# A change to a kernel

A Trainium2 kernel in raw Bass. Each change is traced through the code before it is run; then its result is given, and at the end why.

## The inputs

From the reference program:

~~~python
D_MODEL = 1024
BATCH = 1
SEQ = 512
DEPTH = 2
F32 = jnp.float32
GRID_W = 64
CTX_LEN = 256
N_EVEN = (DEPTH + 1) // 2
N_ODD = DEPTH // 2
DEEPNORM_ALPHA = (2.0 * DEPTH) ** 0.25
DEEPNORM_BETA = (8.0 * DEPTH) ** -0.25
N_MOD = 6
EPS = 1e-6
GDN_HEADS = 4
GDN_DK = 128
GDN_DV = 128
GDN_CONV = 5
GDN_CHUNK = 64
MLA_HEADS = 4
MLA_Q_LORA = 256
MLA_KV_LORA = 256
MLA_NOPE = 128
MLA_ROPE = 64
MLA_DV = 128
Q_BLOCK = 128
ROPE_THETA = 10000.0
NA_HEADS = 8
NA_DH = 64
NA_KH = 8
NA_KW = 16
HG_HEADS = 4
HG_DK = 128
HG_DV = 128
HG_CHUNK = 64
N_EXPERTS = 16
EXPERT_FF = 1024
EC_CAPACITY = 2
GDN_QKV = GDN_HEADS * (2 * GDN_DK + GDN_DV)
EVEN_SPLITS = (GDN_QKV, GDN_HEADS * GDN_DV, 4 * GDN_HEADS, MLA_Q_LORA, MLA_KV_LORA, MLA_ROPE)
EVEN_IN = GDN_QKV + GDN_HEADS * GDN_DV + 4 * GDN_HEADS + MLA_Q_LORA + MLA_KV_LORA + MLA_ROPE
EVEN_MIX = GDN_HEADS * GDN_DV + MLA_HEADS * MLA_DV
NA_QKV = 3 * NA_HEADS * NA_DH
ODD_MIX = NA_HEADS * NA_DH + HG_HEADS * HG_DV
~~~

The reference program's inputs, by name, type and shape:

~~~text
x: float32 [1, 512, 1024]
c: float32 [1, 1024]
ctx: float32 [1, 256, 1024]
c_ctx: float32 [1024]
w_mod: float32 [2, 1024, 6144]
b_mod: float32 [2, 6144]
ln_g: float32 [2, 2, 1024]
ln_b: float32 [2, 2, 1024]
even_w_in: float32 [1, 1024, 2640]
gdn_conv: float32 [1, 5, 1536]
gdn_a_log: float32 [1, 2, 4]
gdn_dt_bias: float32 [1, 2, 4]
gdn_norm: float32 [1, 128]
mla_q_norm: float32 [1, 256]
mla_kv_norm: float32 [1, 256]
mla_w_uq: float32 [1, 256, 768]
mla_w_ukv: float32 [1, 256, 1024]
even_w_out: float32 [1, 1024, 1024]
odd_w_in: float32 [1, 1024, 4096]
na_rpb: float32 [1, 8, 15, 31]
hg_lb: float32 [1, 2, 512]
hg_norm: float32 [1, 128]
odd_w_out: float32 [1, 1024, 1024]
moe_router: float32 [2, 1024, 16]
moe_w_gate: float32 [2, 16, 1024, 1024]
moe_w_up: float32 [2, 16, 1024, 1024]
moe_w_down: float32 [2, 16, 1024, 1024]
~~~

## The kernel

This version passes the check below. Parts that the changes do not touch are left out, as marked.

~~~python
import math
from contextlib import ExitStack
import numpy as np
import concourse.bass as bass
from concourse import mybir
F32 = mybir.dt.float32
I32 = mybir.dt.int32
ALU = mybir.AluOpType
ACT = mybir.ActivationFunctionType
AX = mybir.AxisListType
P = 128
D = 1024
KB = D // P
S_LAT, S_CTX = 512, 256
TOK = S_LAT + S_CTX
NT = TOK // P
CT = S_CTX // P
LT = S_LAT // P
H = 4
HW = H * P
# ... lines 21 to 25 left out
ROPE = 64
GRID = 64
ROWS = S_LAT // GRID
NA_H, NA_D = 8, 64
NA_KH, NA_KW = 8, 16
NE = 16
FF = 1024
CAP_L = 2 * S_LAT // NE
CAP_C = 2 * S_CTX // NE
NEG = -1e30
LEVELS = 7
CW = 256
# ... lines 38 to 44 left out
NA_SCALE = NA_D ** -0.5
def shape_constants():
    i = np.arange(P)
    r, c = i[:, None], i[None, :]
    parts = {"ident": r == c, "ones": np.ones((P, P)),
             "incl0": r <= c, "incl1": r >= c}
# ... lines 51 to 65 left out
    half = ROPE // 4
    inv = 10000.0 ** (-np.arange(half, dtype=np.float32) / half)
    t = np.arange(S_LAT)
    ang = np.concatenate([np.tile((t // GRID)[None] * inv[:, None], (2, 1)),
                          np.tile((t % GRID)[None] * inv[:, None], (2, 1))])
    parts["rope_cos"] = np.tile(np.cos(ang), (2, 1))
    parts["rope_sin"] = np.tile(np.sin(ang), (2, 1))
# ... lines 73 to 78 left out
    where, cols, at = {}, [], 0
# ... lines 80 to 87 left out
def program(nc, t, upto=None, dumps=()):
    es = ExitStack()
    with es:
# ... lines 91 to 93 left out
        def sem(name):
            sem_count[0] += 1
            return es.enter_context(nc.semaphore(name))
        ring = sb("ring", RING * KB * CW)
        X = sb("X", NT * D)[:, :].rearrange("p (t d) -> p t d", t=NT)
        cst = sb("cst", RESIDENT)
        small = sb("small", 2080)
        ARENA = 28700
        arena = sb("arena", ARENA)
        bank = [es.enter_context(nc.psum_tensor(f"bank{i}", [P, 512], F32)) for i in range(8)]
# ... lines 104 to 106 left out
        def A(at, *dims):
            n = int(np.prod(dims))
            assert at + n <= ARENA, (at, dims)
            v = arena[:, at:at + n]
            if len(dims) == 2:
                v = v.rearrange("p (a b) -> p a b", a=dims[0])
            if len(dims) == 3:
                v = v.rearrange("p (a b c) -> p a b c", a=dims[0], b=dims[1])
            return v
# ... lines 116 to 133 left out
        ident, ones = C("ident"), C("ones")
        MC = SM(DEPTH, NMOD * KB, 2)
        BMC = SM(DEPTH, NMOD * KB)
# ... lines 137 to 141 left out
        LB, OML, LBX = COLS[:, 24:32], COLS[:, 32:40], COLS[:, 40:48]
# ... lines 143 to 155 left out
        class Chain:
# ... lines 157 to 162 left out
            def settle(self):
                if self.n:
                    self.e.wait_ge(self.s, self.n)
            def then(self, ins):
                self(ins)
                self.settle()
        dv, ac, po = Chain(dve_step, nc.vector), Chain(act_step, nc.scalar), Chain(pool_step, nc.gpsimd)
        chunks = []
# ... lines 171 to 173 left out
        n_chunks = [0]
# ... lines 175 to 178 left out
        def slot(idx, k=KB, n=CW):
            s = idx % RING
            return ring[:, s * KB * CW:s * KB * CW + k * n].rearrange("p (k n) -> p k n", k=k)
# ... lines 182 to 188 left out
        def phase(name, pe=None, act=None, dve=None, pool=None):
            phases.append((name, pe, act, dve, pool))
            chunks_until.append(n_chunks[0])
        calls = {}
        def base(name, n):
            b = calls.get(name, 0)
            calls[name] = b + n
            return b
        def start(mod):
            n_load = [0]
            def pe():
                nc.tensor.wait_ge(silu_c, 1)
                mod.pe_rows(range(KB))
                mod.pe_turn()
# ... lines 203 to 233 left out
            def dve():
                nc.vector.memset(ROUT, 0.0)
                nc.vector.memset(CPAD, 0.0)
                nc.vector.drain().then_inc(pad_zero, 1)
# ... lines 238 to 246 left out
        silu_c, lb_sub, lb_exp, pad_zero = sem("silu_c"), sem("lb_sub"), sem("lb_exp"), sem("pad_zero")
        first_loaded, consts_loaded = sem("first_loaded"), sem("consts_loaded")
        total_loads_at_start = 16 * 12
        mod_rows, mod_copy, mod_cols, mod_added = (sem(f"mod_{x}") for x in ("rows", "copy", "cols", "added"))
        class Modulation:
# ... lines 252 to 277 left out
            def act(self):
                nc.scalar.wait_ge(mod_rows, self.b + KB)
                nc.scalar.activation(self.copy, self.rows[:, :], ACT.Copy).then_inc(mod_copy, 1)
            def dve(self):
# ... lines 282 to 286 left out
                bias = BMC[:, l, c0:c0 + n].rearrange("p (g f a) -> p g f a", g=4, a=1).to_broadcast([P, 4, 4, 2])
# ... lines 288 to 292 left out
                nc.vector.drain().then_inc(mod_added, 1)
        tr_full_l, tr_full_c, tr_done_l, tr_done_c = (sem(f"tr_{x}") for x in ("full_l", "full_c", "done_l", "done_c"))
        def modulated_transpose(l, part_scale, part_shift, with_ctx=True):
            UT = A(0, KB, TOK)
# ... lines 297 to 313 left out
            def act():
                for k in range(KB):
                    nc.scalar.wait_ge(tr_full_l, b + k + 1)
                    nc.scalar.activation(UT[:, k, S_CTX:TOK], bank[k % 4][:, :], ACT.Identity,
                                         bias=MC[:, l, part_shift * KB + k, 0:1],
                                         scale=MC[:, l, part_scale * KB + k, 0:1]).then_inc(tr_done_l, 1)
            def dve():
                if with_ctx:
                    for k in range(KB):
                        nc.vector.wait_ge(tr_full_c, bc + k + 1)
                        nc.vector.tensor_scalar(UT[:, k, 0:S_CTX], bank[4 + k % 4][:, 0:S_CTX],
                                                MC[:, l, part_scale * KB + k, 1:2],
                                                MC[:, l, part_shift * KB + k, 1:2],
                                                ALU.mult, ALU.add).then_inc(tr_done_c, 1)
            phase(f"ut{l}_{part_scale}", pe=pe, act=act, dve=dve)
        pj_full, pj_act, pj_dve = sem("pj_full"), sem("pj_act"), sem("pj_dve")
        def project(name, jobs, pool=None, act_after=None):
# ... lines 331 to 334 left out
            def pe():
                for i, (idx, products, evacuate) in enumerate(jobs):
                    if i == 0 or jobs[i - 1][0] != idx:
                        wait_chunk(nc.tensor, idx)
                    if i >= 8:
                        nc.tensor.wait_ge((pj_act, pj_dve)[i % 2], (ba, bd)[i % 2] + (i - 8) // 2 + 1)
                    last = products(bank[i % 8])
                    last.then_inc(pj_full, 1)
            def act():
                for i in range(0, len(jobs), 2):
                    nc.scalar.wait_ge(pj_full, b + i + 1)
                    jobs[i][2](nc.scalar, bank[i % 8]).then_inc(pj_act, 1)
                    if act_after and i in act_after:
                        nc.scalar.wait_ge(pj_dve, bd + i // 2)
                        nc.scalar.wait_ge(pj_act, ba + i // 2)
                        act_after[i]()
            def dve():
                for i in range(1, len(jobs), 2):
                    nc.vector.wait_ge(pj_full, b + i + 1)
                    jobs[i][2](nc.vector, bank[i % 8]).then_inc(pj_dve, 1)
            phase(name, pe=pe, act=act, dve=dve, pool=pool)
        def evac(dst, rows=slice(0, P)):
            def go(eng, bk):
                src = bk[rows, 0:int(np.prod(dst.shape[1:]))]
# ... lines 359 to 364 stand in the diff
            for a, b_ in cols:
                def products(bk, a=a, b_=b_):
                    for k in range(kb):
                        mm = nc.tensor.matmul(bk[:, 0:b_ - a], lhs(k), rhs(k, a, b_), start=k == 0, stop=k == kb - 1)
                    return mm
                jobs.append((idx, products, evac(dst(a, b_))))
            return jobs
        ALL = [(0, 384), (384, TOK)]
        LAT = [(S_CTX, TOK)]
        def weights_to_features(src, width, dst, cols, at0=0):
            UT = A(0, KB, TOK)
            jobs = []
            for j in range(width // CW):
                idx = chunk(src[:, j * CW:(j + 1) * CW], KB, CW)
                for f in range(CW // P):
                    jobs += feature_jobs(idx, lambda k, idx=idx, f=f: slot(idx)[:, k, f * P:(f + 1) * P],
# ... lines 381 to 387 stand in the diff
                c0, c1 = j * CW, min(width, (j + 1) * CW)
                idx = chunk(src[:, c0:c1], KB, c1 - c0)
# ... lines 390 to 397 stand in the diff
        P34 = A(6144, 4, TOK)
        KR = A(9216, TOK)
        QN = A(9984, H, TOK)
        QR = A(13056, 2, TOK)
        KN = A(14592, H, TOK)
        VM = A(17664, NT, HW)
        MIXM = A(20736, H, TOK)
# ... lines 405 to 408 left out
        def mla_latents():
            w = t["even_w_in"]
            at = 3 * HW + HW + 16
            UT = A(0, KB, TOK)
            jobs = weights_to_features(w[:, at:at + 2 * CW], 2 * CW, lambda f, a, b: P34[:, f, a:b], ALL)
            idx = chunk(w[:, at + 2 * CW:at + 2 * CW + ROPE], KB, ROPE)
            for a, b_ in ALL:
                def products(bk, a=a, b_=b_):
                    for k in range(KB):
                        for rows in (slice(0, ROPE), slice(ROPE, P)):
                            mm = nc.tensor.matmul(bk[rows, 0:b_ - a], slot(idx, KB, ROPE)[:, k, :], UT[:, k, a:b_],
                                                  start=k == 0, stop=k == KB - 1)
# ... lines 421 to 427 stand in the diff
            def act():
                nc.scalar.wait_ge(consts_loaded, 16)
                nc.scalar.dma_start(ROPE_T, t["consts"][:, RESIDENT:RESIDENT + 1152]).then_inc(loaded, 16)
                for g in range(2):
                    if g:
                        nc.scalar.wait_ge(ms_sum, 2 * g)
                    nc.scalar.activation(SQ, P34[:, 2 * g:2 * g + 2, :], ACT.Square).then_inc(ms_sq, 1)
                    if g:
                        nc.scalar.wait_ge(ms_out, 2)
                    for n, (a, b_) in enumerate(ALL):
                        nc.scalar.wait_ge(ms_sum, 2 * g + n + 1)
                        ac.then(nc.scalar.activation(RN[:, a:b_], bank[2 * g + n][:, 0:b_ - a], ACT.Ln,
                                                     bias=C("eps"), scale=1.0 / (2 * P)))
                        nc.scalar.activation(RN[:, a:b_], RN[:, a:b_], ACT.Exp, scale=-0.5).then_inc(ms_rs, 1)
            def pe():
                for g in range(2):
                    nc.tensor.wait_ge(ms_sq, g + 1)
                    for n, (a, b_) in enumerate(ALL):
                        for k in range(2):
                            mm = nc.tensor.matmul(bank[2 * g + n][:, 0:b_ - a], ones, SQ[:, k, a:b_], start=k == 0, stop=k == 1)
                        mm.then_inc(ms_sum, 1)
            def dve():
                for g in range(2):
                    nc.vector.wait_ge(ms_rs, 2 * g + 2)
                    for k in range(2):
                        v = P34[:, 2 * g + k, :]
                        nc.vector.scalar_tensor_tensor(v, v, (GQ, GKV)[g][:, k:k + 1], RN, ALU.mult, ALU.mult).then_inc(ms_out, 1)
            phase("mla_norm", pe=pe, act=act, dve=dve)
        def mla_up():
            jobs = []
# ... lines 458 to 464 left out
            for j in range(2):
                for a, b_ in ALL:
                    def products(bk, j=j, a=a, b_=b_):
# ... lines 468 to 477 left out
            for tl in range(NT):
                def products(bk, tl=tl):
# ... lines 480 to 486 left out
        rp_full, lnc_loaded = sem("rp_full"), sem("lnc_loaded")
        LNR = A(28560, P)[0:4 * KB * DEPTH, :]
        def mla_rope():
            rows = [QR[:, 0, S_CTX:TOK], QR[:, 1, S_CTX:TOK], KR[:, S_CTX:TOK]]
            TMP = ROW[0][:, 0:512]
            def pe():
                nc.tensor.wait_ge(loaded, rope_loaded)
                for i, x in enumerate(rows):
                    nc.tensor.matmul(bank[i][:, :], R_SWAP, x, start=True, stop=True).then_inc(rp_full, 1)
            def dve():
                nc.vector.wait_ge(loaded, rope_loaded)
                for i, x in enumerate(rows):
                    nc.vector.wait_ge(rp_full, i + 1)
                    dv.settle()
                    dv.then(nc.vector.tensor_tensor(TMP, bank[i][:, :], R_SIN, ALU.mult))
                    dv.then(nc.vector.tensor_tensor(x, x, R_COS, ALU.mult))
                    dv.then(nc.vector.tensor_tensor(x, x, TMP, ALU.add))
            def act():
                for l in range(DEPTH):
                    for i, w in enumerate((t["ln_g"], t["ln_b"])):
                        r = 2 * KB * (2 * l + i)
                        nc.scalar.dma_start(LNR[r:r + 2 * KB, :], w[l].rearrange("j (k p) -> (j k) p", p=P)).then_inc(lnc_loaded, 16)
            phase("mla_rope", pe=pe, act=act, dve=dve)
        rope_loaded = total_loads_at_start + 16
        at_s, at_neg, at_exp, at_p, at_t, at_pt, at_o, at_oc = (
            sem(f"at_{x}") for x in ("scores", "negmax", "exp", "probs", "turned", "turned_copy", "out", "out_copy"))
        def attention(name, pairs, row, pt, scale, pool=None):
            np_ = len(pairs)
            b = base("at", 2 * np_)
            bp = b // 2
            MX = SMALL_ATT
            def score(e, n):
                return bank[2 * e + n]
            def turned_bank(g):
                return bank[4 + g // 4][:, (g % 4) * P:(g % 4 + 1) * P]
            def out_rows(p, e):
                o = pairs[p]["out"][e]
                return bank[7][o[0], o[1]]
            def segments(p):
                at, res = 0, []
                for n, keys in enumerate(pairs[p]["keys"]):
# ... lines 528 to 544 stand in the diff
                            if n == len(parts) - 1:
                                mm.then_inc(at_s, 1)
                def turn(p):
                    tiles = segments(p)[1] // P
                    for e in range(2):
                        nc.tensor.wait_ge(at_p, b + 2 * p + e + 1)
                        if p and not e:
                            nc.tensor.wait_ge(at_pt, bp + p)
                        for j in range(tiles):
                            mm = nc.tensor.transpose(turned_bank(tiles * e + j), row[2 * (p % 2) + e][:, j * P:(j + 1) * P], ident)
                    mm.then_inc(at_t, 1)
                def values(p):
                    tiles = segments(p)[1] // P
# ... lines 558 to 573 stand in the diff
                    if p + 1 < np_:
                        front(p + 1)
                    if p:
                        values(p - 1)
                    if p < np_:
                        turn(p)
            def act():
                def exps(p):
                    parts, total = segments(p)
                    for e in range(2):
# ... lines 584 to 605 stand in the diff
                    if p:
                        nc.scalar.wait_ge(at_o, bp + p)
                    for g in range(0, tiles, 4):
                        ins = nc.scalar.activation(pt[:, g:g + 4, :], bank[4 + g // 4][:, :], ACT.Copy)
# ... lines 610 to 617 stand in the diff
            def dve():
                def maxima(p):
                    parts, total = segments(p)
                    for e in range(2):
                        i = 2 * p + e
                        r, m = row[2 * (p % 2) + e], MX[:, 2 * (p % 2) + e, :]
# ... lines 624 to 652 stand in the diff
                def out(p):
                    nc.vector.wait_ge(at_o, bp + p + 1)
                    dst, src = pairs[p]["dst"]
                    nc.vector.tensor_copy(dst, src(bank[7])).then_inc(at_oc, 1)
                maxima(0)
                for p in range(np_ + 1):
                    if p < np_:
                        normed(p)
                    if p + 1 < np_:
                        maxima(p + 1)
# ... lines 663 to 669 stand in the diff
            for tl in range(NT):
                for hp in range(H // 2):
                    keys = [(0, S_CTX)] if tl < CT else [(0, 512), (512, TOK)]
                    q = slice(tl * P, (tl + 1) * P)
                    def main(bk, e, n, hp=hp, q=q, keys=keys):
                        return nc.tensor.matmul(bk, QN[:, 2 * hp + e, q], KN[:, 2 * hp + e, slice(*keys[n])], start=True, stop=False)
                    def tail(bk, e, n, hp=hp, q=q, keys=keys):
# ... lines 677 to 683 stand in the diff
                             lambda bk: bk[:, 0:2 * P].rearrange("p (e c) -> p e c", e=2))))
            attention("mla_attention", pairs, ROW, PT, MLA_SCALE)
        QT, KT, VT = A(6144, H, TOK), A(9216, H, TOK), A(12288, H, TOK)
        GAP = S_CTX + 4
        RAW = [A(15360, TOK + 8), A(16136, TOK + 8)]
        CONV = [A(16912, TOK + 4), A(17684, TOK + 4)]
        SZ = A(18456, NT, HW)
# ... lines 691 to 694 left out
        cv_full, cv_raw, cv_conv, cv_silu, cv_pad = (sem(f"cv_{x}") for x in ("full", "raw", "conv", "silu", "pad"))
        def gdn_qkv():
            UT = A(0, KB, TOK)
# ... lines 698 to 726 left out
            def pool():
                for r in RAW:
                    for a, b_ in ((0, 2), (S_CTX + 2, S_CTX + 6), (TOK + 6, TOK + 8)):
                        po(nc.gpsimd.memset(r[:, a:b_], 0.0))
                po.settle()
                nc.gpsimd.drain().then_inc(cv_pad, 1)
            def act():
                def raw(f):
# ... lines 735 to 740 left out
                    nc.scalar.activation(r[:, GAP + 130:GAP + 2 + S_LAT], b1[:, 0:384], ACT.Copy).then_inc(cv_raw, 1)
                def silu(f):
# ... lines 743 to 745 left out
                    nc.scalar.activation(d[:, S_CTX:TOK], c[:, GAP:GAP + S_LAT], ACT.Silu).then_inc(cv_silu, 1)
# ... lines 747 to 774 left out
        nm_sq, nm_sum, nm_rs, nm_bc, nm_out = (sem(f"nm_{x}") for x in ("sq", "sum", "rs", "bc", "out"))
        dc_g = sem("dc_g")
        cum = {x: sem(f"cum_{x}") for x in ("rows", "sums", "cols", "col_copy", "last", "last_copy", "sum_exps")}
# ... lines 778 to 786 left out
        tk_full, tk_done = sem("tk_full"), sem("tk_done")
        ab_rows, ab_copy, ab_cols = (sem(f"ab_{x}") for x in ("rows", "copy", "cols"))
        def gdn_prepare():
            UT = A(0, KB, TOK)
            w = t["even_w_in"]
            AW = 32
            i_ab = chunk(w[:, 4 * HW:4 * HW + AW], KB, AW)
            i_sz = [chunk(w[:, 3 * HW + j * CW:3 * HW + (j + 1) * CW], KB, CW) for j in range(HW // CW)]
# ... lines 795 to 800 stand in the diff
            SQ = [A(21900 + TOK * i, TOK) for i in range(4)]
            TA, TB, TC, TD = (A(24972 + 48 * i, NT, 8) for i in range(4))
            RS = A(25164, TOK)
            ROW = [A(25932, TOK)[0:H, :], A(26700, TOK)[0:H, :]]
            BT = [A(27468, 12, 4)[0:H], A(27516, 12, 4)[0:H]]
            E1, E2, E3 = (A(27564 + 48 * i, NT, 2 * H) for i in range(3))
            ABS = A(27708, TOK)
# ... lines 808 to 816 left out
            def pe():
# ... lines 818 to 827 left out
                def spread_units(us):
                    for u in us:
                        i, hf = units[u]
                        rows = slice(32 * (i % 4), 32 * (i % 4 + 1))
# ... lines 832 to 865 left out
                for d in range(2):
# ... lines 867 to 869 left out
                    mm.then_inc(cum["rows"], 1)
# ... lines 871 to 902 left out
            def act():
                def gate_out(n):
                    j, tl = sz_jobs[n]
                    nc.scalar.wait_ge(pj_full, b_sz + n + 1)
                    nc.scalar.activation(SZ[:, tl, j * CW:(j + 1) * CW], bank[4 + n % 2][:, 0:CW], ACT.Copy).then_inc(pj_act, 1)
# ... lines 908 to 912 left out
                def token_out(i):
                    x, y, tl = items[i]
                    nc.scalar.wait_ge(tk_full, i + 1)
                    nc.scalar.activation(y[:, tl, :], bank[i % 4][:, :], ACT.Copy).then_inc(tk_done, 1)
# ... lines 917 to 919 left out
                nc.scalar.activation(ABS[:, 0:512], bank[0][:, :], ACT.Copy).then_inc(ab_copy, 1)
# ... lines 921 to 950 left out
            def dve():
# ... lines 952 to 1008 left out
                def normed(us):
                    for u in us:
                        i, hf = units[u]
                        x, h = blocks[i]
                        v = x[:, h, hf * HALF:(hf + 1) * HALF]
                        nc.vector.wait_ge(nm_bc, u + 1)
                        nc.vector.tensor_tensor(v, v, spread[u % 4][:, 0:HALF], ALU.mult).then_inc(nm_out, 1)
# ... lines 1016 to 1119 left out
                    nc.tensor.wait_ge(gd["exps"], 2 * n + d + 1)
# ... lines 1121 to 1370 left out
        gt_sq, gt_rs, gt_ready, gt_full, gt_done = (sem(f"gt_{x}") for x in ("sq", "rs", "ready", "full", "done"))
        bc_full, bc_done = sem("bc_full"), sem("bc_done")
# ... lines 1373 to 1379 left out
        def spread_out(bk, dst, u):
            nc.scalar.activation(dst[:, u // 2, (u % 2) * 512:(u % 2 + 1) * 512], bk[:, :], ACT.Copy).then_inc(bc_done, 1)
        def gated_norm(l, O, Z, SQ, MIX, tiles, mod=None, fetch=None):
# ... lines 1383 to 1395 left out
            def act():
                if fetch:
                    fetch()
                for row, src in ((LNG, t["ln_g"]), (LNB, t["ln_b"])):
                    nc.scalar.dma_start(row, src[l, 0:1, :].to_broadcast([P, D])).then_inc(loaded, 16)
# ... lines 1401 to 1409 left out
                nc.scalar.activation(R, R, ACT.Exp, scale=-0.5).then_inc(gt_rs, 1)
                for i in range(nt):
                    nc.scalar.wait_ge(gt_full, bt + i + 1)
                    nc.scalar.activation(MIX[:, :, i * P:(i + 1) * P], heads(bank[i % 4][:, :]), ACT.Copy).then_inc(gt_done, 1)
# ... lines 1414 to 1418 left out
            def dve():
                nc.vector.wait_ge(gt_sq, b + 1)
                nc.vector.tensor_reduce(R, SQ.rearrange("p t (h c) -> p (t h) c", h=H), AX.X, ALU.add).then_inc(gt_rs, 1)
# ... lines 1422 to 1429 left out
            def pe():
# ... lines 1431 to 1434 left out
                if l == 0:
                    nc.tensor.wait_ge(lnc_loaded, 16 * 2 * DEPTH)
                    nc.tensor.wait_ge(bc_done, be + 5)
                    nc.tensor.transpose(bank[4][:, 0:4 * KB * DEPTH], LNR, ident[0:4 * KB * DEPTH, 0:4 * KB * DEPTH]).then_inc(bc_full, 1)
                if mod:
                    mod.pe_rows(range(KB))
                for i in range(nt):
# ... lines 1442 to 1445 left out
                        nc.tensor.wait_ge(gt_done, bt + i - 3)
                    for h in range(H):
                        mm = nc.tensor.transpose(bank[i % 4][:, h * P:(h + 1) * P], O[:, i, h * P:(h + 1) * P], ident)
                    mm.then_inc(gt_full, 1)
                if mod:
                    mod.pe_turn()
# ... lines 1452 to 1491 stand in the diff
        def hgrn_projections():
            w = t["odd_w_in"][:, 3 * HW:]
            jobs = weights_to_features(w[:, 0:HW], HW, lambda f, a, b: HQ[:, f, a - S_CTX:b - S_CTX], LAT)
            for d in range(2):
                z = ZT[:, d, :].rearrange("p (h n) -> p h n", h=H)
                jobs += weights_to_features(w[:, (1 + d) * HW:(2 + d) * HW], HW, lambda f, a, b, z=z: z[:, f, a:b], ALL)
            jobs += weights_to_tokens(w[:, 3 * HW:4 * HW], HW, lambda tl, a, b: HV[:, tl, a:b], range(NT))
            jobs += weights_to_tokens(w[:, 4 * HW:5 * HW], HW, lambda tl, a, b: SG[:, tl - CT, a:b], range(CT, NT))
# ... lines 1500 to 1517 left out
        def hgrn_gates(n):
            for d in range(2):
                z, ks = hg_decays(n, d), HKS[n % 2][d]
                if n > 1:
                    nc.scalar.wait_ge(hg["turn"], HG_0 + 2 * (n - 2) + d + 1)
# ... lines 1523 to 1525 left out
                for h in range(H):
                    nc.scalar.activation(ks[:, h, :], ks[:, h, :], ACT.Copy, scale=OML[:, 4 * d + h:4 * d + h + 1])
                    ins = nc.scalar.activation(z[:, h, :], z[:, h, :], ACT.Identity,
                                               bias=LB[:, 4 * d + h:4 * d + h + 1], scale=OML[:, 4 * d + h:4 * d + h + 1])
                ins.then_inc(hg["sig"], 1)
        def hgrn_scan():
            S, AT, KRT = (hg_pair() for _ in range(3))
            QB = [hg_pair() for _ in range(2)]
# ... lines 1534 to 1554 left out
            def products(n, d, j):
# ... lines 1556 to 1573 left out
            def pe():
# ... lines 1575 to 1592 left out
                def turn(n, d):
                    nc.tensor.wait_ge(hg["fin"], per_tile(n, d))
                    if n:
                        nc.tensor.wait_ge(hg["done"], per_tile(n - 1, d))
                    for h in range(H):
                        mm = nc.tensor.transpose(heads(bk(d, 3)[:, :])[:, h, :], KS[n % 2][d][:, h, :], ident)
                    mm.then_inc(hg["turn"], 1)
                def level(n, l, d):
                    keys = KS[n % 2][d]
                    queries = HQ[:, :, tile(n, d)[2]] if l == 0 else QB[n % 2][d]
# ... lines 1603 to 1671 left out
                nc.scalar.wait_ge(hg["turn"], per_tile(n, d))
# ... lines 1673 to 1802 left out
        def turned(tile_, k, banks):
            c0 = (k % 2) * 2 * P + (tile_ % 2) * P
            return banks[k // 2][:, c0:c0 + P]
# ... lines 1806 to 1824 left out
        def residual_of_layer_1():
            nc.gpsimd.wait_ge(loaded, residual_loads[0])
            for tl in range(CT, NT):
                po.then(nc.gpsimd.tensor_tensor(X[:, tl, :], X[:, tl, :], EG_, ALU.mult))
                po(nc.gpsimd.tensor_tensor(X[:, tl, :], X[:, tl, :], EB_, ALU.add))
# ... lines 1830 to 1847 left out
                def turn(p):
                    if p:
                        nc.tensor.wait_ge(tn_done, bp + p)
                    elif spreads:
                        nc.tensor.wait_ge(bc_done, calls["bcd"])
                    turn_pair(tiles[2 * p], bl + 2 * p, turns, bp + p)
# ... lines 1854 to 1968 left out
            def act():
                nc.scalar.wait_ge(rt["log"], o + 1)
                nc.scalar.activation(LGS[:, S_CTX:TOK], bank[0][:, :], ACT.Copy).then_inc(rt["copy"], 1)
                nc.scalar.wait_ge(rt["max"], o + 1)
                nc.scalar.activation(aff, aff, ACT.Exp).then_inc(rt["exp"], 1)
# ... lines 1974 to 2161 left out
            def half(hf):
                return slice(hf * CAP_L, (hf + 1) * CAP_L)
# ... lines 2164 to 2592 left out
        gated_norm(0, OG, SZ, A(15360, NT, HW), MIX0, list(range(NT)), mod=(1, 1, (5, 6), 27720), fetch=fetch_mla)
# ... lines 2594 to 2601 left out
        gated_norm(1, OH, SG, A(2048, LT, HW), MIXH, list(range(LT)), mod=(1, 2, (5, 6), 17408))
# ... lines 2603 to 2676 left out
    off = np.clip(w[None] - w[:, None] + NA_KW - 1, 0, 2 * NA_KW - 2)
# ... lines 2678 to 2700 left out
~~~

## The check

Each version is built for the chip and then run in the instruction-level simulator with its race detector on. The run must end, and the outputs must be finite and agree with the reference within bounds. A version can fail by a data race, a semaphore race, a deadlock, NaN or inf, wrong values, a read of memory that it has not written, or a refusal by the build. The simulator fills memory that was never written with NaN and refuses most reads of bytes that still belong to an earlier tile.

## Change 1, to the kernel above

~~~diff
--- before.py
+++ after.py
@@ -359,6 +359,15 @@
                 if eng is nc.scalar:
                     return nc.scalar.activation(dst, src, ACT.Copy)
                 return nc.vector.tensor_copy(dst, src)
+            go.dst = dst
+            return go
+        def scaled(evacuate, scale):
+            dst = evacuate.dst
+            def go(eng, bk):
+                src = bk[:, 0:int(np.prod(dst.shape[1:]))]
+                if eng is nc.scalar:
+                    return nc.scalar.activation(dst, src, ACT.Copy, scale=scale)
+                return nc.vector.tensor_scalar(dst, src, scale, None, ALU.mult)
             return go
         def feature_jobs(idx, lhs, rhs, kb, cols, dst, silu=False):
             jobs = []
@@ -381,7 +390,7 @@
                                          lambda k, a, b_: UT[:, k, a:b_], KB, cols,
                                          lambda a, b_, j=j, f=f: dst(j * (CW // P) + f, a, b_))
             return jobs
-        def weights_to_tokens(src, width, dst, tiles):
+        def weights_to_tokens(src, width, dst, tiles, tokens=None):
             UT = A(0, KB, TOK)
             jobs = []
             for j in range((width + CW - 1) // CW):
@@ -390,8 +399,8 @@
                 for tl in tiles:
                     def products(bk, idx=idx, tl=tl, n=c1 - c0):
                         for k in range(KB):
-                            mm = nc.tensor.matmul(bk[:, 0:n], UT[:, k, tl * P:(tl + 1) * P],
-                                                  slot(idx, KB, n)[:, k, :], start=k == 0, stop=k == KB - 1)
+                            lhs = tokens(tl, k) if tokens else UT[:, k, tl * P:(tl + 1) * P]
+                            mm = nc.tensor.matmul(bk[:, 0:n], lhs, slot(idx, KB, n)[:, k, :], start=k == 0, stop=k == KB - 1)
                         return mm
                     jobs.append((idx, products, evac(dst(tl, c0, c1))))
             return jobs
@@ -421,7 +430,7 @@
                     return mm
                 jobs.append((idx, products, evac(KR[:, a:b_])))
             project("mla_latents", jobs)
-        bias_in = [sem(f"bias_in{i}") for i in range(4)]
+        bias_in, bias_made = [sem(f"bias_in{i}") for i in range(2)], sem("bias_made")
         ms_sq, ms_sum, ms_rs, ms_out = (sem(f"ms_{x}") for x in ("sq", "sum", "rs", "out"))
         def mla_norm():
             SQ, RN = A(23808, 2, TOK), A(25344, TOK)
@@ -528,17 +537,14 @@
                     res.append((n, at, keys))
                     at += keys
                 return res, at
-            def biased(p):
-                return pairs[p]["bias"] is not None
             def pe():
                 def front(p):
                     parts, _ = segments(p)
                     if p:
-                        nc.tensor.wait_ge(at_neg if biased(p) else at_exp, b + 2 * p)
-                    if pairs[p]["main"]:
-                        for e in range(2):
-                            for n, a, keys in parts:
-                                pairs[p]["main"](score(e, n)[:, 0:keys], e, n)
+                        nc.tensor.wait_ge(at_exp, b + 2 * p)
+                    for e in range(2):
+                        for n, a, keys in parts:
+                            pairs[p]["main"](score(e, n)[:, 0:keys], e, n)
                     for n, a, keys in parts:
                         for e in range(2):
                             mm = pairs[p]["tail"](score(e, n)[:, 0:keys], e, n)
@@ -558,16 +564,10 @@
                     nc.tensor.wait_ge(at_pt, bp + p + 1)
                     if p:
                         nc.tensor.wait_ge(at_oc, bp + p)
-                    if pairs[p]["together"]:
+                    for e in range(2):
                         for j in range(tiles):
-                            for e in range(2):
-                                mm = nc.tensor.matmul(out_rows(p, e), pairs[p]["v"](j, e), pt[:, tiles * e + j, :],
-                                                      start=j == 0, stop=j == tiles - 1)
-                    else:
-                        for e in range(2):
-                            for j in range(tiles):
-                                mm = nc.tensor.matmul(out_rows(p, e), pairs[p]["v"](j, e), pt[:, tiles * e + j, :],
-                                                      start=j == 0, stop=j == tiles - 1)
+                            mm = nc.tensor.matmul(out_rows(p, e), pairs[p]["v"](j, e), pt[:, tiles * e + j, :],
+                                                  start=j == 0, stop=j == tiles - 1)
                     mm.then_inc(at_o, 1)
                 front(0)
                 for p in range(np_ + 1):
@@ -584,22 +584,10 @@
                         i = 2 * p + e
                         r, m = row[2 * (p % 2) + e], MX[:, 2 * (p % 2) + e, :]
                         nc.scalar.wait_ge(at_neg, b + i + 1)
-                        if biased(p):
-                            ins = nc.scalar.activation(r[:, 0:total], r[:, 0:total], ACT.Exp, bias=m[:, 3:4],
-                                                       scale=1.0, accum_out=m[:, 4:5])
-                        else:
-                            for n, a, keys in parts:
-                                ins = nc.scalar.activation(r[:, a:a + keys], score(e, n)[:, 0:keys], ACT.Exp, bias=m[:, 3:4],
-                                                           scale=scale, accum_out=m[:, 4 + n:5 + n])
+                        for n, a, keys in parts:
+                            ins = nc.scalar.activation(r[:, a:a + keys], score(e, n)[:, 0:keys], ACT.Exp, bias=m[:, 3:4],
+                                                       scale=scale, accum_out=m[:, 4 + n:5 + n])
                         ins.then_inc(at_exp, 1)
-                def plain(p):
-                    n, a, keys = segments(p)[0][1]
-                    for e in range(2):
-                        nc.scalar.wait_ge(at_s, b + 2 * p + e + 1)
-                        if p >= 2:
-                            nc.scalar.wait_ge(at_t, bp + p - 1)
-                        nc.scalar.activation(row[2 * (p % 2) + e][:, a:a + keys], score(e, n)[:, 0:keys], ACT.Copy,
-                                             scale=scale).then_inc(at_raw, 1)
                 def turned(p):
                     tiles = 2 * segments(p)[1] // P
                     nc.scalar.wait_ge(at_t, bp + p + 1)
@@ -610,8 +598,6 @@
                     ins.then_inc(at_pt, 1)
                 for p in range(np_ + 1):
                     if p < np_:
-                        if biased(p):
-                            plain(p)
                         exps(p)
                     if p:
                         turned(p - 1)
@@ -624,29 +610,19 @@
                         nc.vector.wait_ge(at_s, b + i + 1)
                         if p >= 2:
                             nc.vector.wait_ge(at_t, bp + p - 1)
-                        if not biased(p):
-                            for n, a, keys in parts:
-                                dv(nc.vector.tensor_reduce(m[:, n:n + 1], score(e, n)[:, 0:keys], AX.X, ALU.max))
-                            dv.settle()
-                            if len(parts) == 2:
-                                dv.then(nc.vector.tensor_tensor(m[:, 0:1], m[:, 0:1], m[:, 1:2], ALU.max))
-                            nc.vector.tensor_scalar(m[:, 3:4], m[:, 0:1], -scale, None, ALU.mult).then_inc(at_neg, 1)
-                        else:
-                            n, a, keys = parts[0]
-                            bias, loaded_ = pairs[p]["bias"](e)
-                            nc.vector.wait_ge(*loaded_)
-                            dv.then(nc.vector.scalar_tensor_tensor(r[:, 0:keys], score(e, n)[:, 0:keys], scale, bias,
-                                                                   ALU.mult, ALU.add))
-                            nc.vector.wait_ge(at_raw, i + 1)
-                            dv.then(nc.vector.tensor_reduce(m[:, 0:1], r[:, 0:total], AX.X, ALU.max))
-                            nc.vector.tensor_scalar(m[:, 3:4], m[:, 0:1], -1.0, None, ALU.mult).then_inc(at_neg, 1)
+                        for n, a, keys in parts:
+                            dv(nc.vector.tensor_reduce(m[:, n:n + 1], score(e, n)[:, 0:keys], AX.X, ALU.max))
+                        dv.settle()
+                        if len(parts) == 2:
+                            dv.then(nc.vector.tensor_tensor(m[:, 0:1], m[:, 0:1], m[:, 1:2], ALU.max))
+                        nc.vector.tensor_scalar(m[:, 3:4], m[:, 0:1], -scale, None, ALU.mult).then_inc(at_neg, 1)
                 def normed(p):
                     parts, total = segments(p)
                     for e in range(2):
                         i = 2 * p + e
                         r, m = row[2 * (p % 2) + e], MX[:, 2 * (p % 2) + e, :]
                         nc.vector.wait_ge(at_exp, b + i + 1)
-                        if not biased(p) and len(parts) == 2:
+                        if len(parts) == 2:
                             dv.then(nc.vector.tensor_tensor(m[:, 4:5], m[:, 4:5], m[:, 5:6], ALU.add))
                         dv.then(nc.vector.reciprocal(m[:, 6:7], m[:, 4:5]))
                         nc.vector.tensor_scalar(r[:, 0:total], r[:, 0:total], m[:, 6:7], None, ALU.mult).then_inc(at_p, 1)
@@ -663,7 +639,6 @@
                     if p:
                         out(p - 1)
             phase(name, pe=pe, act=act, dve=dve, pool=pool)
-        at_raw = sem("at_raw")
         SMALL_ATT = SM(4, 8)
         def mla_attention():
             pairs = []
@@ -677,7 +652,7 @@
                         rr = slice(ROPE * e, ROPE * (e + 1))
                         return nc.tensor.matmul(bk, QR[rr, hp, q], KR[rr, slice(*keys[n])], start=False, stop=True)
                     pairs.append(dict(
-                        keys=[b_ - a for a, b_ in keys], main=main, tail=tail, bias=None, together=False,
+                        keys=[b_ - a for a, b_ in keys], main=main, tail=tail,
                         v=lambda j, e, hp=hp: VM[:, j, (2 * hp + e) * P:(2 * hp + e + 1) * P],
                         out=[(slice(0, P), slice(e * P, (e + 1) * P)) for e in range(2)],
                         dst=(MIXM[:, 2 * hp:2 * hp + 2, q],
@@ -795,6 +770,7 @@
             sz_jobs = [(j, tl) for j in range(HW // CW) for tl in range(NT)]
             n_sz = len(sz_jobs)
             b_sz, b_ev = base("pj", n_sz), base("pja", n_sz)
+            chunks.append((n_chunks[0], make_band_bias, None, None))
             released[i_ab] = (ab_rows, 2)
             for j, idx in enumerate(i_sz):
                 released[idx] = (pj_full, b_sz + (j + 1) * NT)
@@ -1452,40 +1428,165 @@
             phase(f"gated_norm{l}", pe=pe, act=act, dve=dve)
         NQ, NK, NV = A(6144, H, S_LAT), A(8192, H, TOK), A(11264, NT, HW)
         MIXN = A(14336, H, S_LAT)
-        TZ = [A(at, 16 * GRID) for at in (16384, 17408, 23040, 24064)]
-        NROW = [A(18432, TOK), A(19200, TOK), A(21504, TOK), A(22272, TOK)]
-        NPT = A(19968, 2 * NT, P)
+        NBAND = 2 * P
+        TZ = [A(16384, 2, LT * NBAND), A(23040, 2, LT * NBAND)]
+        NROW = [A(18432 + 512 * i, 512) for i in range(6)]
+        NPT = A(21504, 8, P)
+        TZ_ZERO = 25088
+        BAND_DRAM = nc.dram_tensor("band_bias_dram", (2 * LT, NA_H, 16, 16 * 16), F32, kind="Internal").ap()
+        def band(ap, g):
+            v = ap.rearrange("p (r b c) -> p r b c", r=ROWS, c=8)
+            return v[:, :, 0:8:7, :] if g == 0 else v[:, :, 2 * g - 1:2 * g + 1, :]
+        def bands_of(i):
+            return (i, (i + 1) % LT)
+        def make_band_bias(sp):
+            for i in range(LT):
+                rows = t["rpb_tables"][16 * i:16 * (i + 1), :, :].rearrange("w h (k c) -> h w k c", c=GRID)
+                for s, g in enumerate(bands_of(i)):
+                    dst = BAND_DRAM[2 * i + s].rearrange("h w (k c) -> h w k c", c=16)
+                    parts = ((0, 8, 0), (GRID - 8, GRID, 8)) if g == 0 else ((16 * g - 8, 16 * g + 8, 0),)
+                    for a, b_, to in parts:
+                        for hh in range(0, NA_H, 4):
+                            sp.dma_start(dst[hh:hh + 4, :, :, to:to + b_ - a], rows[hh:hh + 4, :, :, a:b_]).then_inc(bias_made, 16)
+        N_MADE = 2 * (2 * LT + 2)
+        def load_band_bias(hp):
+            for r in range(ROWS):
+                src = BAND_DRAM[:, 2 * hp:2 * hp + 2, :, (ROWS - 1 - r) * 16:(2 * ROWS - 1 - r) * 16].rearrange("a h w k -> w h a k")
+                dst = TZ[hp % 2][16 * r:16 * (r + 1), :, :].rearrange("p h (a k) -> p h a k", k=P)
+                nc.gpsimd.dma_start(dst, src).then_inc(bias_in[hp % 2], 16)
         def na_projections():
             w = t["odd_w_in"]
+            UT = A(0, KB, TOK)
             jobs = weights_to_features(w[:, 0:HW], HW, lambda f, a, b: NQ[:, f, a - S_CTX:b - S_CTX], LAT)
+            jobs = [(idx, products, scaled(evacuate, NA_SCALE)) for idx, products, evacuate in jobs]
             jobs += weights_to_features(w[:, HW:2 * HW], HW, lambda f, a, b: NK[:, f, a:b], ALL)
-            jobs += weights_to_tokens(w[:, 2 * HW:3 * HW], HW, lambda tl, a, b: NV[:, tl, a:b], range(NT))
-            project("na_projections", jobs, pool=residual_of_layer_1)
+            def tokens(tl, k):
+                return UT[:, k, tl * P:(tl + 1) * P] if tl < CT else band(UT[:, k, S_CTX:TOK], tl - CT)
+            jobs += weights_to_tokens(w[:, 2 * HW:3 * HW], HW, lambda tl, a, b: NV[:, tl, a:b], range(NT), tokens)
+            def pool():
+                residual_of_layer_1()
+                po.settle()
+                nc.gpsimd.memset(A(TZ_ZERO, NBAND), 0.0)
+                nc.gpsimd.wait_ge(bias_made, 16 * N_MADE)
+                for hp in range(2):
+                    load_band_bias(hp)
+            project("na_projections", jobs, pool=pool)
         def na_attention():
-            pairs = []
-            for hp in range(NA_H // 2):
-                for i in range(LT):
-                    q = slice(i * P, (i + 1) * P)
-                    off = NA_KH - 1 - 2 * i
-                    def tail(bk, e, n, hp=hp, q=q):
-                        rr = slice(NA_D * e, NA_D * (e + 1))
-                        return nc.tensor.matmul(bk, NQ[rr, hp, q], NK[rr, hp, (slice(S_CTX, TOK), slice(0, S_CTX))[n]],
-                                                start=True, stop=True)
-                    def bias(e, hp=hp, off=off):
-                        tz = 2 * (hp % 2) + e
-                        return TZ[tz][:, off * GRID:(off + ROWS) * GRID], (bias_in[tz], 16 * (hp // 2 + 1))
-                    pairs.append(dict(
-                        keys=[S_LAT, S_CTX], main=None, tail=tail, bias=bias, together=True,
-                        v=lambda j, e, hp=hp: NV[:, (CT + j) % NT, (2 * hp + e) * NA_D:(2 * hp + e + 1) * NA_D],
-                        out=[(slice(NA_D * e, NA_D * (e + 1)), slice(0, P)) for e in range(2)],
-                        dst=(MIXN[:, hp, q], lambda bk: bk[:, 0:P])))
-            n_at = calls["at"]
+            pairs = [(hp, i) for hp in range(NA_H // 2) for i in range(LT)]
+            np_ = len(pairs)
+            b = base("at", 2 * np_)
+            bp = b // 2
+            MX = SMALL_ATT.rearrange("p a b -> p (a b)").rearrange("p (a b) -> p a b", b=4)
+            def scores(p, e):
+                return bank[2 * (p % 2) + e]
+            def row(p, e):
+                return NROW[2 * (p % 3) + e]
+            def stat(p, e):
+                return MX[:, 2 * (p % 3) + e, :]
+            def half(e):
+                return slice(NA_D * e, NA_D * (e + 1))
+            def queries(x, i):
+                return x.rearrange("p (r w) -> p r w", r=ROWS)[:, :, 16 * i:16 * (i + 1)]
+            def bias(p, e):
+                hp, i = pairs[p]
+                at = (16384, 23040)[hp % 2] + e * LT * NBAND + i * NBAND
+                span = TZ_ZERO - at
+                return arena[:, at:at + 2 * span].rearrange("p (a s) -> p a s", a=2)[:, :, 0:NBAND]
+            def pe():
+                def front(p):
+                    hp, i = pairs[p]
+                    if p >= 2:
+                        nc.tensor.wait_ge(at_neg, b + 2 * (p - 2) + 2)
+                    for s, g in enumerate(bands_of(i)):
+                        for e in range(2):
+                            nc.tensor.matmul(scores(p, e)[:, s * P:(s + 1) * P], queries(NQ[half(e), hp, :], i),
+                                             band(NK[half(e), hp, S_CTX:TOK], g), start=True, stop=True)
+                    for e in range(2):
+                        nc.tensor.matmul(scores(p, e)[:, NBAND:512], queries(NQ[half(e), hp, :], i), NK[half(e), hp, 0:S_CTX],
+                                         start=True, stop=True).then_inc(at_s, 1)
+                def turn(p):
+                    for e in range(2):
+                        nc.tensor.wait_ge(at_p, b + 2 * p + e + 1)
+                        if p and not e:
+                            nc.tensor.wait_ge(at_pt, bp + p)
+                        for j in range(4):
+                            mm = nc.tensor.transpose(bank[4 + e][:, j * P:(j + 1) * P], row(p, e)[:, j * P:(j + 1) * P], ident)
+                    mm.then_inc(at_t, 1)
+                def values(p):
+                    hp, i = pairs[p]
+                    tiles = [CT + g for g in bands_of(i)] + list(range(CT))
+                    nc.tensor.wait_ge(at_pt, bp + p + 1)
+                    if p >= 2:
+                        nc.tensor.wait_ge(at_oc, bp + p - 1)
+                    for j, tl in enumerate(tiles):
+                        for e in range(2):
+                            h = 2 * hp + e
+                            mm = nc.tensor.matmul(bank[6 + p % 2][half(e), 0:P], NV[:, tl, h * NA_D:(h + 1) * NA_D], NPT[:, 4 * e + j, :],
+                                                  start=j == 0, stop=j == 3)
+                    mm.then_inc(at_o, 1)
+                front(0)
+                front(1)
+                for p in range(np_ + 1):
+                    if p + 2 < np_:
+                        front(p + 2)
+                    if p:
+                        values(p - 1)
+                    if p < np_:
+                        turn(p)
+            def act():
+                def exps(p):
+                    for e in range(2):
+                        r, m = row(p, e), stat(p, e)
+                        nc.scalar.wait_ge(at_neg, b + 2 * p + e + 1)
+                        nc.scalar.activation(r, r, ACT.Exp, bias=m[:, 0:1], scale=-1.0, accum_out=m[:, 1:2]).then_inc(at_exp, 1)
+                def turned(p):
+                    nc.scalar.wait_ge(at_t, bp + p + 1)
+                    if p:
+                        nc.scalar.wait_ge(at_o, bp + p)
+                    for e in range(2):
+                        ins = nc.scalar.activation(NPT[:, 4 * e:4 * e + 4, :], bank[4 + e][:, :], ACT.Copy)
+                    ins.then_inc(at_pt, 1)
+                for p in range(np_ + 1):
+                    if p < np_:
+                        exps(p)
+                    if p:
+                        turned(p - 1)
+            def dve():
+                def maxima(p):
+                    hp, i = pairs[p]
+                    if i == 0:
+                        nc.vector.wait_ge(bias_in[hp % 2], 16 * ROWS * (hp // 2 + 1))
+                    for e in range(2):
+                        r, m = row(p, e), stat(p, e)
+                        nc.vector.wait_ge(at_s, b + 2 * p + e + 1)
+                        if p >= 3:
+                            nc.vector.wait_ge(at_t, bp + p - 2)
+                        nc.vector.tensor_tensor_reduce(r.rearrange("p (a s) -> p a s", a=2), scores(p, e)[:, :].rearrange("p (a s) -> p a s", a=2),
+                                                       bias(p, e), -1.0, -NEG, ALU.add, ALU.min, m[:, 0:1]).then_inc(at_neg, 1)
+                def normed(p):
+                    for e in range(2):
+                        r, m = row(p, e), stat(p, e)
+                        nc.vector.wait_ge(at_exp, b + 2 * p + e + 1)
+                        dv.then(nc.vector.reciprocal(m[:, 2:3], m[:, 1:2]))
+                        nc.vector.tensor_scalar(r, r, m[:, 2:3], None, ALU.mult).then_inc(at_p, 1)
+                def out(p):
+                    hp, i = pairs[p]
+                    nc.vector.wait_ge(at_o, bp + p + 1)
+                    nc.vector.tensor_copy(queries(MIXN[:, hp, :], i), bank[6 + p % 2][:, 0:P].rearrange("p (r w) -> p r w", r=ROWS)).then_inc(at_oc, 1)
+                maxima(0)
+                maxima(1)
+                for p in range(np_ + 1):
+                    if p < np_:
+                        normed(p)
+                    if p + 2 < np_:
+                        maxima(p + 2)
+                    if p:
+                        out(p - 1)
             def pool():
-                for h in range(NA_H):
-                    if h >= 4:
-                        nc.gpsimd.wait_ge(at_neg, n_at + 2 * LT * (h // 2 - 1))
-                    nc.gpsimd.dma_start(TZ[h % 4], t["rpb_tables"][:, h, :]).then_inc(bias_in[h % 4], 16)
-            attention("na_attention", pairs, NROW, NPT, NA_SCALE, pool=pool)
+                for hp in range(2, NA_H // 2):
+                    nc.gpsimd.wait_ge(at_neg, b + 2 * LT * (hp - 1))
+                    load_band_bias(hp)
+            phase("na_attention", pe=pe, act=act, dve=dve, pool=pool)
         HQ, ZT = A(6144, H, S_LAT), A(16384, 2, H * TOK)
         HV, SG = A(22528, NT, HW), A(25600, LT, HW)
         OH = A(8192, LT, HW)
~~~

### Trace

**1. The hunks.**
- `go.dst`, `scaled`: evacuation from a bank with a multiply, on ScalarE or VectorE.
- `weights_to_tokens`: optional stationary pattern `tokens(tl, k)`.
- `bias_in` drops from four semaphores to two, and `bias_made` is new.
- `attention` loses its biased branches, `together` and `at_raw`.
- `gdn_prepare` appends a `make_band_bias` callback to `chunks`.
- The layer-1 attention is rewritten. TZ is 16384..18432 and 23040..25088, NROW 18432..21504, NPT 21504..22528, a zero block 25088..25344. Scores use banks 0-3, transposes 4-5, outputs 6-7. `BAND_DRAM` is a new DRAM buffer.

**2. MLA path.** Only MLA still calls `attention`, and it had `bias=None`, `together=False`. The retained waits are the unbiased ones: `at_exp`, `b + 2 * p` in `front`, `at_t` for p >= 2, and `at_oc` in `values`. `at_raw` has no printed remaining user. This path is unchanged.

**3. Band geometry.** Does each query find all its keys? Query group i holds columns 16i..16i+15. i=0 takes bands 0 (columns 0..7 and 56..63) and 1 (8..23), and its windows end by 23. i=1 takes columns 8..39, and query 31 needs 23..38. i=3 takes 40..55 and band 0, so 48..63 is present. Both K and V use `band`, and V tile `CT + g` agrees with `[CT + g for g in bands_of(i)]`. `0:8:7` picks blocks 0 and 7. The geometry holds.

**4. Bias table.** `make_band_bias` issues two head halves per part. There are eight (i, s) entries, and g=0 occurs twice (i=0, i=3) with two parts, so 10 parts give 20 DMAs. `N_MADE = 2*(8+2) = 20`, and the wait is 320. For query row r the load slices from (7-r)*16 for 128 elements: r=0 gives 112..240, r=7 gives 0..128. The destination is 16 partitions by 2 heads by 8*128, and 8*128 = LT*NBAND = 1024. Eight DMAs per hp give 128, equal to `16 * ROWS`. The handler that runs the callback is left out.

**5. Arithmetic.** The reduce is called with -1.0, initial 1e30, `add`, `min`. If it forms -(score+bias) and its minimum, m0 is minus the row maximum, and `Exp(scale=-1.0, bias=m0)` gives exp(s-max). Masked entries become zero. Q was already multiplied by `NA_SCALE`. One input is PSUM and one SBUF, within the single-PSUM-input rule of the Trainium skill's PSUM page. The Trainium skill does not describe this call itself.

**6. Score banks and rows.** p=0: banks 0,1; p=1: banks 2,3; `front(2)` waits for `at_neg` b+2, both reads of pair 0. p=15 waits b+28, covering pair 13. The half-height matmuls for e=0 and e=1 use different banks, so the two row tiles never share one. Rows rotate by three: maxima(3) waits `at_t` bp+1, after pair 0's transposes. The same wait follows `at_p` for pair 0, so its statistics are free. `reciprocal` is settled before the multiply.

**7. Transposes and outputs.** `turn(p)` waits `at_pt` bp+p before overwriting banks 4,5. `turned(p)` waits `at_o` bp+p before overwriting NPT. `values(2)` waits `at_oc` bp+1, for bank 6 of pair 0; `values(15)` waits bp+14, for pair 13. The two e outputs lie in different quadrants, each group with its own `start`.

**8. Deadlock.** PE issues front 0, 1, 2, then turn(0). DVE does maxima 0, 1, then normed(0), which needs only exps(0). ScalarE runs exps(0), exps(1), turned(0). At the last trip p=16 only values(15), turned(15), out(15) remain. Every wait has an earlier producer.

**9. TZ reload.** hp=2 waits `at_neg` b+8, exactly pairs 0..3 with two heads. hp=3 waits b+16. The `bias_in` values 128 and 256 are each preceded by the earlier wait.

**10. The `bias` view.** at=16384 gives span=8704, so the intermediate slice is 16384..33792, past ARENA=28700. After `[:, :, 0:NBAND]` the elements are 16384..16639 and 25088..25343, in range. The final address pattern is therefore legal; whether the intermediate slice is refused, clamped or passed is builder behaviour not printed. A refusal would be a build failure, so this is a real second risk. `A(...)` would have asserted, but this line slices `arena` directly.

**11. The zero block.** Who orders its write before VectorE's read? Pool runs `po.settle()`, then `nc.gpsimd.memset(A(TZ_ZERO, NBAND), 0.0)` with no `then_inc`, no `po(...)`, no drain. It then waits on `bias_made`, a semaphore of the sync DMAs, and issues the 16 loads. `po.settle()` stands before the memset. VectorE's first reader, maxima(0), waits `bias_in[0]` >= 128 and `at_s`, and reads 25088..25343 through `bias(0, e)`.

`bias_in` is incremented by DMA completions. Those DMAs write TZ, not the zero block. Can they vouch for the memset? The Trainium skill's GPSIMD page says completion gates what waits on the instruction's semaphore and does not hold back the next Pool instruction. Its PSUM page says a later increment is no completion signal unless attached to the engine instruction or a drain. Hence the DMAs being issued after the memset does not prove its completion. The residual chain's increments precede it. Other code here closes memsets with `nc.gpsimd.drain().then_inc(cv_pad, 1)` or `nc.vector.drain().then_inc(pad_zero, 1)`. The pool function in `na_attention` adds no compute increment either. Nothing printed closes this pair.

**12. Earlier users of the regions.** The first TZ loads still follow `residual_of_layer_1` on the Pool queue. The last earlier user of 25088..25344 cannot be judged from the printed lines.

**13. Weighing.** The attention pipeline, counts and masking close. The memset of the zero block against VectorE's reduce has no completion edge in the printed lines. The overlong slice would be met sooner if the builder checks it, but the printed lines do not establish that. The forecast is a data race on the zero block, with a build refusal second. A pass is possible if Pool DMA issue is treated as following completion of the memset.

Verdict before the run: it fails with a data race (chance of passing: 40 in 100).

### Result

The version was refused by the build.

~~~text
AssertionError: matmul: the stationary operand (lhsT) lowers to [[28700, 128], [64, 8], [56, 2], [1, 8]], which must be a [K, M] pattern with exactly one free dimension (got 4 dims including the partition dim); slice or rearrange lhsT so its free dims merge (the compiler back end: "RHS AP can only have one free dimension")
  line 2727, in _: run(nc.tensor, 0)
  line 2722, in run: parts[which]()
  line 341, in pe: last = products(bank[i % 8])
  line 403, in products: mm = nc.tensor.matmul(bk[:, 0:n], lhs, slot(idx, KB, n)[:, k, :], start=k == 0, stop=k == KB - 1)
~~~

## Why change 1 failed

Another version passed the same check. Against the failing version (the hunks that bear on the fault; 2 others are left out):

~~~diff
--- before.py
+++ after.py
@@ -364,7 +364,7 @@
         def scaled(evacuate, scale):
             dst = evacuate.dst
             def go(eng, bk):
-                src = bk[:, 0:int(np.prod(dst.shape[1:]))]
+                src = bk[:, 0:S_LAT].rearrange("p (r i w) -> p r i w", r=dst.shape[1], i=dst.shape[2])
                 if eng is nc.scalar:
                     return nc.scalar.activation(dst, src, ACT.Copy, scale=scale)
                 return nc.vector.tensor_scalar(dst, src, scale, None, ALU.mult)
@@ -430,7 +430,7 @@
                     return mm
                 jobs.append((idx, products, evac(KR[:, a:b_])))
             project("mla_latents", jobs)
-        bias_in, bias_made = [sem(f"bias_in{i}") for i in range(2)], sem("bias_made")
+        bias_in, bias_made, banded = [sem(f"bias_in{i}") for i in range(2)], sem("bias_made"), sem("banded")
         ms_sq, ms_sum, ms_rs, ms_out = (sem(f"ms_{x}") for x in ("sq", "sum", "rs", "out"))
         def mla_norm():
             SQ, RN = A(23808, 2, TOK), A(25344, TOK)
@@ -1429,11 +1429,11 @@
         NQ, NK, NV = A(6144, H, S_LAT), A(8192, H, TOK), A(11264, NT, HW)
         MIXN = A(14336, H, S_LAT)
         NBAND = 2 * P
-        TZ = [A(16384, 2, LT * NBAND), A(23040, 2, LT * NBAND)]
-        NROW = [A(18432 + 512 * i, 512) for i in range(6)]
-        NPT = A(21504, 8, P)
-        TZ_ZERO = 25088
-        BAND_DRAM = nc.dram_tensor("band_bias_dram", (2 * LT, NA_H, 16, 16 * 16), F32, kind="Internal").ap()
+        NROW = [A(16384 + 512 * i, 512) for i in range(6)]
+        NPT = A(19456, 8, P)
+        TZ_ZERO, TZ_AT = 20480, (20736, 22784)
+        TZ = [A(at, 2, LT * NBAND) for at in TZ_AT]
+        BAND_DRAM = nc.dram_tensor("band_bias_dram", (NA_H, 2 * LT, 16, 16 * 16), F32, kind="Internal").ap()
         def band(ap, g):
             v = ap.rearrange("p (r b c) -> p r b c", r=ROWS, c=8)
             return v[:, :, 0:8:7, :] if g == 0 else v[:, :, 2 * g - 1:2 * g + 1, :]
@@ -1441,29 +1441,40 @@
             return (i, (i + 1) % LT)
         def make_band_bias(sp):
             for i in range(LT):
-                rows = t["rpb_tables"][16 * i:16 * (i + 1), :, :].rearrange("w h (k c) -> h w k c", c=GRID)
                 for s, g in enumerate(bands_of(i)):
-                    dst = BAND_DRAM[2 * i + s].rearrange("h w (k c) -> h w k c", c=16)
                     parts = ((0, 8, 0), (GRID - 8, GRID, 8)) if g == 0 else ((16 * g - 8, 16 * g + 8, 0),)
-                    for a, b_, to in parts:
-                        for hh in range(0, NA_H, 4):
-                            sp.dma_start(dst[hh:hh + 4, :, :, to:to + b_ - a], rows[hh:hh + 4, :, :, a:b_]).then_inc(bias_made, 16)
-        N_MADE = 2 * (2 * LT + 2)
+                    for h in range(NA_H):
+                        src = t["rpb_tables"][16 * i:16 * (i + 1), h, :].rearrange("w (k c) -> w k c", c=GRID)
+                        dst = BAND_DRAM[h, 2 * i + s].rearrange("w (k c) -> w k c", c=16)
+                        for a, b_, to in parts:
+                            sp.dma_start(dst[:, :, to:to + b_ - a], src[:, :, a:b_]).then_inc(bias_made, 16)
+        N_MADE = NA_H * (2 * LT + 2)
         def load_band_bias(hp):
             for r in range(ROWS):
-                src = BAND_DRAM[:, 2 * hp:2 * hp + 2, :, (ROWS - 1 - r) * 16:(2 * ROWS - 1 - r) * 16].rearrange("a h w k -> w h a k")
-                dst = TZ[hp % 2][16 * r:16 * (r + 1), :, :].rearrange("p h (a k) -> p h a k", k=P)
+                src = BAND_DRAM[2 * hp:2 * hp + 2, :, :, (ROWS - 1 - r) * 16:(2 * ROWS - 1 - r) * 16].rearrange("h a w k -> w (h a) k")
+                dst = TZ[hp % 2][16 * r:16 * (r + 1), :, :].rearrange("p h (a k) -> p (h a) k", k=P)
                 nc.gpsimd.dma_start(dst, src).then_inc(bias_in[hp % 2], 16)
         def na_projections():
             w = t["odd_w_in"]
             UT = A(0, KB, TOK)
-            jobs = weights_to_features(w[:, 0:HW], HW, lambda f, a, b: NQ[:, f, a - S_CTX:b - S_CTX], LAT)
+            jobs = weights_to_features(w[:, 0:HW], HW, lambda f, a, b: NQ[:, f, :].rearrange("p (i r w) -> p r i w", i=LT, r=ROWS), LAT)
             jobs = [(idx, products, scaled(evacuate, NA_SCALE)) for idx, products, evacuate in jobs]
+            UTB = A(16384, KB, S_LAT)
             jobs += weights_to_features(w[:, HW:2 * HW], HW, lambda f, a, b: NK[:, f, a:b], ALL)
             def tokens(tl, k):
-                return UT[:, k, tl * P:(tl + 1) * P] if tl < CT else band(UT[:, k, S_CTX:TOK], tl - CT)
+                if tl < CT:
+                    return UT[:, k, tl * P:(tl + 1) * P]
+                nc.tensor.wait_ge(banded, 1)
+                return UTB[:, k, (tl - CT) * P:(tl - CT + 1) * P]
             jobs += weights_to_tokens(w[:, 2 * HW:3 * HW], HW, lambda tl, a, b: NV[:, tl, a:b], range(NT), tokens)
             def pool():
+                for k in range(KB):
+                    for g in range(LT):
+                        src = band(UT[:, k, S_CTX:TOK], g)
+                        dst = UTB[:, k, g * P:(g + 1) * P].rearrange("p (r b c) -> p r b c", r=ROWS, b=2)
+                        po(nc.gpsimd.tensor_copy(dst, src))
+                po.settle()
+                nc.gpsimd.drain().then_inc(banded, 1)
                 residual_of_layer_1()
                 po.settle()
                 nc.gpsimd.memset(A(TZ_ZERO, NBAND), 0.0)
@@ -1486,12 +1497,11 @@
             def half(e):
                 return slice(NA_D * e, NA_D * (e + 1))
             def queries(x, i):
-                return x.rearrange("p (r w) -> p r w", r=ROWS)[:, :, 16 * i:16 * (i + 1)]
+                return x[:, i * P:(i + 1) * P]
             def bias(p, e):
                 hp, i = pairs[p]
-                at = (16384, 23040)[hp % 2] + e * LT * NBAND + i * NBAND
-                span = TZ_ZERO - at
-                return arena[:, at:at + 2 * span].rearrange("p (a s) -> p a s", a=2)[:, :, 0:NBAND]
+                span = TZ_AT[hp % 2] + e * LT * NBAND + i * NBAND - TZ_ZERO
+                return arena[:, TZ_ZERO:TZ_ZERO + 2 * span].rearrange("p (a s) -> p a s", a=2)[:, :, 0:NBAND]
             def pe():
                 def front(p):
                     hp, i = pairs[p]
@@ -1572,7 +1582,7 @@
                 def out(p):
                     hp, i = pairs[p]
                     nc.vector.wait_ge(at_o, bp + p + 1)
-                    nc.vector.tensor_copy(queries(MIXN[:, hp, :], i), bank[6 + p % 2][:, 0:P].rearrange("p (r w) -> p r w", r=ROWS)).then_inc(at_oc, 1)
+                    nc.vector.tensor_copy(MIXN[:, hp, :].rearrange("p (r w) -> p r w", r=ROWS)[:, :, 16 * i:16 * (i + 1)], bank[6 + p % 2][:, 0:P].rearrange("p (r w) -> p r w", r=ROWS)).then_inc(at_oc, 1)
                 maxima(0)
                 maxima(1)
                 for p in range(np_ + 1):
~~~

The message decides the case: a stationary operand must have exactly one free dimension.

`weights_to_tokens` now passes `tokens(tl, k)` as `lhs`. For `tl` = 2, that is `band(UT[:, k, S_CTX:TOK], 0)`, which views columns as r, b, c and takes `v[:, :, 0:8:7, :]`. Rows step by 64 (8 of them), blocks by 7 × 8 = 56 (2), columns by 1 (8). With the partition step 28700 this is exactly the printed pattern: three free dimensions. Groups 1 to 3 merge b and c but still leave `[64, 8], [1, 16]`, so they break the rule too.

The same fault stands in `front`: `queries(NQ[half(e), hp, :], i)` is stationary with `[64, 8], [1, 16]`.

The repair cures both. Pool copies each band into contiguous `UTB`, TensorE waits on `banded`, and the moved regions free 16384..20480 for it. `scaled` writes NQ in group order, so `queries` becomes `x[:, i * P:(i + 1) * P]`. The moving operand `band(NK[half(e), hp, S_CTX:TOK], g)` stays strided in the passing version, so the limit there falls on the stationary side. The old `UT[:, k, tl * P:(tl + 1) * P]` was one contiguous run.

On a chip. The build refuses this version, so no program exists and nothing reaches a chip.

The trace in hindsight. Step 3 is where the fault was missed. Its column selection is right, but it stopped at "The geometry holds", without lowering `band(UT[:, k, S_CTX:TOK], tl - CT)` to steps and counts in its new role as stationary operand. `0:8:7` over blocks of 8 in rows of 64 shows three free dimensions at once. Step 6 likewise checked banks and waits in `front` but not the shape of `queries(...)`, also stationary.

Step 13 was therefore wrong to say that the attention pipeline closes and to look for a refusal only at the overlong slice: two stationary operands were illegal.

Step 11 forecast a race on the zero block. The passing version keeps that order: `nc.gpsimd.memset(A(TZ_ZERO, NBAND), 0.0)` without an increment, then the wait and the loads. Its pass means the simulator raised nothing.

Step 10 was right that 16384 + 2 × 8704 = 33792 exceeds 28700. That site was not reached. In the passing version the largest span is 4096, ending at 28672, inside the arena. Step 4's counts are correct.

To carry over. When a change replaces a matmul's stationary slice with a rearranged or strided view, write its steps and counts after merging and check that exactly one free dimension remains, at every matmul that uses such a view as lhsT.
